# A change to a kernel

A Trainium2 kernel in Tile. Each change is traced through the code before it is run; then its result is given, and at the end why.

## The inputs

From the reference program:

~~~python
D_MODEL = 1024
BATCH = 1
SEQ = 2048
DEPTH = 1
EXPAND = 2
D_MIX = EXPAND * D_MODEL
D_FOURIER = D_MIX // 2
D_GLA = D_MIX - D_FOURIER
N_FOURIER_GROUPS = 4
FOURIER_GROUP = D_FOURIER // N_FOURIER_GROUPS
N_GLA_HEADS = 4
D_GLA_KEY = D_GLA // 2
GLA_HEAD_K = D_GLA_KEY // N_GLA_HEADS
GLA_HEAD_V = D_GLA // N_GLA_HEADS
GATE_RANK = 16
GATE_LOGIT_NORMALIZER = 16.0
CHUNK = 64
EPS = 1e-6
SPLIT_SIZES = (D_FOURIER, D_FOURIER, D_GLA_KEY, D_GLA_KEY, D_GLA, D_GLA, GATE_RANK, GATE_RANK)
D_IN_PROJ = D_FOURIER * 2 + D_GLA_KEY * 2 + D_GLA * 2 + GATE_RANK * 2
kernel_name = "hymba_fnet_bigla_adaln_encoder"
_drawn_inputs = setup_inputs
def setup_inputs(seed: int = 0) -> dict:
    key = jax.random.key(seed)
    ks = jax.random.split(key, 16)
    f32 = jnp.float32
    nrm = lambda k, shape, s: jax.random.normal(k, shape, f32) * s
    return {
        "x": nrm(ks[0], (BATCH, SEQ, D_MODEL), 1.0),
        "c": nrm(ks[1], (BATCH, D_MODEL), 1.0),
        "norm_g": 1.0 + nrm(ks[2], (DEPTH, D_MODEL), 0.02),
        "w_ada": nrm(ks[3], (DEPTH, D_MODEL, 3 * D_MODEL), D_MODEL ** -0.5),
        "b_ada": nrm(ks[4], (DEPTH, 3 * D_MODEL), 0.02),
        "w_in": nrm(ks[5], (DEPTH, D_MODEL, D_IN_PROJ), D_MODEL ** -0.5),
        "w_fmap": nrm(ks[6], (DEPTH, N_FOURIER_GROUPS, FOURIER_GROUP, FOURIER_GROUP), FOURIER_GROUP ** -0.5),
        "w_af": nrm(ks[7], (DEPTH, GATE_RANK, D_GLA_KEY), GATE_RANK ** -0.5),
        "b_af": nrm(ks[8], (DEPTH, D_GLA_KEY), 0.1),
        "w_ab": nrm(ks[9], (DEPTH, GATE_RANK, D_GLA_KEY), GATE_RANK ** -0.5),
        "b_ab": nrm(ks[10], (DEPTH, D_GLA_KEY), 0.1),
        "gla_norm_g": 1.0 + nrm(ks[11], (DEPTH, D_GLA), 0.02),
        "w_out": nrm(ks[12], (DEPTH, D_MIX, D_MODEL), D_MIX ** -0.5),
        "final_g": 1.0 + nrm(ks[13], (D_MODEL,), 0.02),
    }
def setup_inputs(seed=0):
    import zlib
    import numpy as np
    out = dict(_drawn_inputs(seed))
    spreads = {}
    factors = {'norm_g': 3.886, 'b_af': 4.513, 'b_ab': 3.995, 'gla_norm_g': 8.0, 'final_g': 2.733}
    for name, (base, spread) in spreads.items():
        noise = np.random.default_rng([zlib.crc32(name.encode()), seed]).standard_normal(out[name].shape)
        drawn = base * np.exp(spread * noise) if base else spread * noise
        out[name] = __import__('jax').numpy.asarray(drawn.astype(out[name].dtype))
    for name, factor in factors.items():
        out[name] = (out[name] * factor).astype(out[name].dtype)
    return out
~~~

## The kernel

This version passes the check below. Parts that the changes do not touch are left out, as marked.

~~~python
import math
from contextlib import ExitStack
import numpy as np
import concourse.bass as bass
import concourse.bacc as bacc
import concourse.tile as tile
from concourse import mybir
from concourse._compat import with_exitstack
from concourse.bass_utils import run_bass_kernel_spmd
F32 = mybir.dt.float32
F32R = mybir.dt.float32r
BF16 = mybir.dt.bfloat16
U8 = mybir.dt.uint8
AF = mybir.ActivationFunctionType
ALU = mybir.AluOpType
PSUM = bass.MemoryType.PSUM
DRAM = bass.MemoryType.DRAM
P = 128
L = 2048
D = 1024
KT = D // P
NG = 4
WC = 264
EPS = 1e-6
SLOT = {0: (8, None), 8: (9, None), 4: (10, 11), 2: (13, 15), 6: (12, 14),
        5: (1, 5), 3: (0, 4), 1: (3, 7), 7: (2, 6)}
PAIRS = [(0, 8), (1, 2), (3, 4), (5, 6), (7,)]
@with_exitstack
def hybrid_kernel(ctx, tc, i, out):
    nc = tc.nc
    V, S, G, T = nc.vector, nc.scalar, nc.gpsimd, nc.tensor
    def load(dst, src):
        nc.sync.dma_start(dst, src)
    def store(dst, src):
        nc.sync.dma_start(dst, src)
    def split(hi, lo, src):
        S.activation(hi, src, AF.Copy)
        V.tensor_tensor(lo, src, hi.bitcast(F32), ALU.subtract)
    def mm3(ps, terms):
        n = 3 * len(terms)
        k = 0
        for (ah, al, bh, bl) in terms:
            for a, b in ((ah, bh), (ah, bl), (al, bh)):
                T.matmul(ps, a, b, start=(k == 0), stop=(k == n - 1))
                k += 1
    dram = ctx.enter_context(tc.tile_pool(name="dram", bufs=1, space=DRAM))
    qd_ = dram.tile([P, 8, 4, 256], F32, name="q_d")
    kd_ = dram.tile([P, 8, 4, 256], F32, name="k_d")
    vd_ = dram.tile([16, P, 4 * WC], F32, name="v_d")
    rd_ = dram.tile([P, 16, 8, P], F32, name="r_d")
    yd_ = dram.tile([P, 16, 8, P], F32, name="yf_d")
    gd_ = dram.tile([P, L], F32, name="g_d")
    sd_ = dram.tile([16, 2, P, 256], F32, name="sb_d")
    fd_ = dram.tile([P, NG, 1024], F32, name="fold_d")
    gt_ = dram.tile([P, D], F32, name="gate_d")
    wd_ = dram.tile([16, P, D], F32, name="wo_d")
    od_ = dram.tile([16, 2, P, 512], F32, name="ob_d")
    cp = ctx.enter_context(tc.tile_pool(name="const", bufs=1))
    ident = cp.tile([P, P], F32, name="ident")
    ones = cp.tile([P, P], F32, name="ones")
    gs = cp.tile([P, KT], F32, name="gs")
    shift = cp.tile([P, KT], F32, name="shift")
    cact = cp.tile([P, KT], F32, name="cact")
    mhalf = cp.tile([P, 4], F32, name="mhalf")
    gcol = cp.tile([P, KT], F32, name="gcol")
    V.memset(ones[:], 1.0)
    V.memset(mhalf[:], -0.5)
    big = ctx.enter_context(tc.tile_pool(name="big", bufs=8))
    def big_tile(name):
        return big.tile([P, 4096], F32R, tag="big", name=name)
    def big_f32(name):
        return big.tile([P, 4096], F32, tag="big", name=name)
    ph1 = ExitStack()
    wp = ph1.enter_context(tc.tile_pool(name="w", bufs=3, side="right"))
    sp = ph1.enter_context(tc.tile_pool(name="stage", bufs=2, side="right"))
    pj = ph1.enter_context(tc.tile_pool(name="pj", bufs=3, space=PSUM, side="right"))
    fstack = ExitStack()
    up = fstack.enter_context(tc.tile_pool(name="u", bufs=1))
    pf = fstack.enter_context(tc.tile_pool(name="pf", bufs=1, space=PSUM))
    def pj_tile():
        return pj.tile([P, 512], F32, tag="pj", name="pj")
    def load_w_half(src, cols, h, pool=None):
        if pool is None:
            stg = sp.tile([P, 4, WC], F32, tag="wst", name="wst", bufs=1)
        else:
            stg = pool.tile([P, 4, 256], F32, tag="wst0", name="wst", bufs=2)
        load(stg[:, :, 0:cols], src[:, 4 * h:4 * h + 4, :])
        hi = wp.tile([P, 4, WC], F32R, tag="whi", name="whi")
        lo = wp.tile([P, 4, WC], F32R, tag="wlo", name="wlo")
        split(hi[:, :, 0:cols], lo[:, :, 0:cols], stg[:, :, 0:cols])
        return hi, lo
    def load_w(src, cols):
        return [load_w_half(src, cols, h) for h in range(2)]
    def stage_tile():
        return sp.tile([P, 512], F32, tag="st", name="st")
    def evac_q(blk, dst, scale, c, b, ps):
        s = stage_tile()
        S.activation(s[:], ps, AF.Copy, scale=scale)
        store(dst[:, 2 * b:2 * b + 2, 2 * (blk % 2) + c, :], s[:].rearrange("p (a t) -> p a t", a=2))
    hT = []
    with ExitStack() as st_stack:
        st = st_stack.enter_context(tc.tile_pool(name="start", bufs=2))
        ccol = st.tile([P, KT], F32, name="ccol", bufs=1)
        bcol = st.tile([P, KT, 2], F32, name="bcol", bufs=1)
        ng = st.tile([P, KT], F32, name="ng", bufs=1)
# ... lines 106 to 109 left out
        load(gcol[:], i["gla_g"])
        S.activation(cact[:], ccol[:], AF.Silu)
        def new_h(b):
            hT.append(tuple(big_tile(f"hT_{n}{b}")[:].rearrange("p (k t) -> p k t", k=KT) for n in ("hi", "lo")))
            return hT[b]
        def modulate(hi, lo, x, k, n):
            g_, s_ = gs[:, k:k + 1], shift[:, k:k + 1]
            if n != 512 and k in (1, 3, 5, 7):
                V.tensor_scalar(x, x, g_, s_, ALU.mult, ALU.add)
                V.tensor_copy(hi, x)
                V.tensor_tensor(lo, x, hi.bitcast(F32), ALU.subtract)
                return
            S.activation(hi, x, AF.Identity, bias=s_, scale=g_)
            if n == 512:
                rest = st.tile([P, 512], F32, tag="rest", name="rest")
                S.activation(rest[:], hi.bitcast(F32), AF.Identity, bias=s_, scale=-1.0)
                V.scalar_tensor_tensor(lo, x, g_, rest[:], ALU.mult, ALU.add)
            else:
                V.tensor_scalar(x, x, g_, s_, ALU.mult, ALU.add)
                V.tensor_tensor(lo, x, hi.bitcast(F32), ALU.subtract)
        def load_rows(tt):
            xr = st.tile([P, D], F32, tag="xr", name="xr", bufs=2)
            load(xr[:], i["x"][tt * P:(tt + 1) * P, :])
            return xr
        def rms(xr, pin=False):
            ms = st.tile([P, 2], F32, tag="ms", name="ms", bufs=4)
            sq = S.activation(xr[:], xr[:], AF.Square, accum_out=ms[:, 0:1])
            if pin:
                tc.keep_in_program_order(sq)
            G.tensor_scalar(ms[:, 1:2], ms[:, 0:1], 1.0 / D, EPS, ALU.mult, ALU.add)
            rs = st.tile([P, 1], F32, tag="rs", name="rs", bufs=4)
            G.tensor_tensor(rs[:], ms[:, 1:2], mhalf[:, 0:1], ALU.pow)
            return rs
        def load_x(hb):
            b, o = hb // 2, (hb % 2) * 256
            xb = st.tile([P, KT, 256], F32, tag="xb", name="xb", bufs=2)
            load(xb[:], i["xT"][b][:, :, o:o + 256])
            return xb
        def bcast_rstd(pair):
            rb = pf.tile([P, 256], F32, tag="pq", name="rb", bufs=2)
            for t in range(2):
                T.matmul(rb[:, t * P:(t + 1) * P], pair[t][:, 0:1].to_broadcast([P, P]), ident[:],
                         start=True, stop=True)
            return rb
        xt = up.tile([P, KT, 512], F32, tag="U", name="xt")
        ada = [big_f32(f"ada{j}") for j in range(4)]
        fin = big_f32("fold_in")
        fout = big_f32("fold_out")
        tabs = fin[:, 0:1024].rearrange("p (k w) -> p k w", k=2)
        wf = fin[:, 1024:3072].rearrange("p (g k d) -> p g k d", g=NG, k=2)
        def ada_block(j):
            return ada[j // 2][:, (j % 2) * 2048:(j % 2 + 1) * 2048].rearrange("p (k w) -> p k w", k=KT)
        wst0 = []
        def load_wst(h):
            stg = st.tile([P, 4, 256], F32, tag="wst0", name="wst", bufs=2)
            load(stg[:], i["w_in"][0][:, 4 * h:4 * h + 4, :])
            wst0.append(stg)
        for n in range(2):
            load(xt[:, 4 * n:4 * n + 4], i["xT"][0][:, 4 * n:4 * n + 4])
        load(tabs, i["chtab"].rearrange("k p w -> p k w"))
        load(wf[:, 0:2], i["w_fmap"][0:2].rearrange("g (k p) d -> p g k d", p=P))
        load(wf[:, 2:4], i["w_fmap"][2:4].rearrange("g (k p) d -> p g k d", p=P))
        load(ada_block(0), i["w_ada"][0])
        load_wst(0)
        load(ada_block(1), i["w_ada"][1])
        load(ada_block(2), i["w_ada"][2])
        load(ada_block(3), i["w_ada"][3])
        load_wst(1)
        load(ada_block(4), i["w_ada"][4])
        load(ada_block(5), i["w_ada"][5])
        load(ada_block(6), i["w_ada"][6])
        load(ada_block(7), i["w_ada"][7])
        rows = [load_rows(4), load_rows(5)]
        xb = load_x(2)
        def split_wst(h):
            hi = wp.tile([P, 4, WC], F32R, tag="whi", name="whi")
            lo = wp.tile([P, 4, WC], F32R, tag="wlo", name="wlo")
            S.activation(hi[:, :, 0:256], wst0[h][:], AF.Copy)
            KO(V.tensor_tensor(lo[:, :, 0:256], wst0[h][:], hi[:, :, 0:256].bitcast(F32), ALU.subtract))
            w_u0.append((hi, lo))
        p8 = st_stack.enter_context(tc.tile_pool(name="p8", bufs=1, space=PSUM))
        def fold(g):
            for w in range(2):
                ps = p8.tile([P, 2, 256], F32, tag="fold", name="fold")
                for ct in range(2):
                    for k in range(2):
                        T.matmul(ps[:, ct, :], tabs[:, k, w * 256 + ct * P:w * 256 + (ct + 1) * P], wf[:, g, k, :],
                                 start=(k == 0), stop=(k == 1))
                S.activation(fout[:, (2 * g + w) * 512:(2 * g + w + 1) * 512], ps[:].rearrange("p c d -> p (c d)"),
                             AF.Copy)
        KO = tc.keep_in_program_order
        w_u0 = []
        ssum = st.tile([P, 512], F32, tag="ssum", name="ssum", bufs=1)
        for k in range(KT):
# ... lines 204 to 206 left out
            sq = st.tile([P, 512], F32, tag="rest", name="sq")
            S.activation(sq[:], xt[:, k, :], AF.Square)
            KO(V.tensor_tensor(ssum[:], ssum[:], sq[:], ALU.add))
        b1 = st.tile([P, KT], F32, name="b1", bufs=1)
        KO(V.tensor_scalar(b1[:], bcol[:, :, 1], 1.0, None, ALU.add))
        fold(0)
        ss = pf.tile([P, 4], F32, tag="pq", name="ss", bufs=2)
        for t in range(4):
            T.matmul(ss[:, t:t + 1], ssum[:, t * P:(t + 1) * P], ones[:, 0:1], start=True, stop=True)
        ms0 = st.tile([P, 4], F32, name="ms0", bufs=1)
        rs0 = st.tile([P, 4], F32, name="rs0", bufs=1)
        rb0 = st.tile([P, 512], F32, name="rb0", bufs=1)
        accs = {}
        def accum(j):
            wa = ada_block(j)
            acc = accs[j] = st.tile([P, 256], F32, tag="acc", name="acc")
            if False:
                G.tensor_scalar(acc[:], wa[:, 0], cact[:, 0:1], None, ALU.mult)
                for k in range(1, KT):
                    G.tensor_scalar(wa[:, k], wa[:, k], cact[:, k:k + 1], None, ALU.mult)
                    G.tensor_tensor(acc[:], acc[:], wa[:, k], ALU.add)
                return
            KO(V.tensor_scalar(acc[:], wa[:, 0], cact[:, 0:1], None, ALU.mult))
            for k in range(1, KT):
                KO(V.scalar_tensor_tensor(acc[:], wa[:, k], cact[:, k:k + 1], acc[:], ALU.mult, ALU.add))
        hi0, lo0 = new_h(0)
        u_ps = [pj_tile() for _ in range(3)] + [pf.tile([P, 512], F32, tag="mp", name="quad", bufs=2)]
        V.tensor_scalar(ms0[:], ss[:], 1.0 / D, EPS, ALU.mult, ALU.add)
        G.tensor_tensor(rs0[:], ms0[:], mhalf[:], ALU.pow)
        rbp = pf.tile([P, 512], F32, tag="pq", name="rbp", bufs=2)
        for t in range(4):
            T.matmul(rbp[:, t * P:(t + 1) * P], rs0[:, t:t + 1].to_broadcast([P, P]), ident[:], start=True, stop=True)
        S.activation(rb0[:], rbp[:], AF.Copy)
        accum(0)
        split_wst(0)
        fold(1)
        for j in range(KT):
            wa = ada_block(j)
            cps = pf.tile([P, 2], F32, tag="pq", name="cps", bufs=2)
            for w in range(2):
                if j in (2, 4, 6):
                    for k in range(KT):
                        T.matmul(cps[:, w:w + 1], wa[:, k, w * P:(w + 1) * P], cact[:, k:k + 1],
                                 start=(k == 0), stop=(k == KT - 1))
                else:
# ... lines 252 to 254 left out
            KO(V.scalar_tensor_tensor(gs[:, j:j + 1], cps[:, 1:2], b1[:, j:j + 1], ng[:, j:j + 1], ALU.add, ALU.mult))
            g_, s_ = gs[:, j:j + 1], shift[:, j:j + 1]
            hi, lo = hi0[:, j, :], lo0[:, j, :]
            KO(S.activation(hi, xt[:, j, :], AF.Identity, bias=s_, scale=g_))
            rest = st.tile([P, 512], F32, tag="rest", name="rest")
            KO(S.activation(rest[:], hi.bitcast(F32), AF.Identity, bias=s_, scale=-1.0))
            for n in {0: (1,), 1: (3,), 3: (5,), 5: (7,)}.get(j, ()):
                accum(n)
            KO(V.scalar_tensor_tensor(lo, xt[:, j, :], g_, rest[:], ALU.mult, ALU.add))
            if j == 2:
                split_wst(1)
            if j == 5:
                pair = [rms(x, True) for x in rows]
            wh, wl = (x[:, j % 4, 0:256] for x in w_u0[j // 4])
            for t in range(4):
                ts_ = slice(t * P, (t + 1) * P)
                for n, (a, b) in enumerate(((hi[:, ts_], wh), (hi[:, ts_], wl), (lo[:, ts_], wh))):
                    T.matmul(u_ps[t][:, 0:256], a, b, start=(j == 0 and n == 0), stop=(j == KT - 1 and n == 2))
        for g in range(2, NG):
            fold(g)
        for hb in range(2, 8):
            b, o = hb // 2, (hb % 2) * 256
            if hb % 2 == 0:
                new_h(b)
            if hb == 5:
                store(fd_, fout[:].rearrange("p (g w) -> p g w", g=NG))
            if hb > 2:
                rows, xb = [load_rows(2 * hb), load_rows(2 * hb + 1)], load_x(hb)
                pair = [rms(x) for x in rows]
            rb = bcast_rstd(pair)
            if hb == 2:
                for k in range(KT):
                    V.tensor_tensor(xb[:, k], xb[:, k], rb[:], ALU.mult)
            else:
                rbs = st.tile([P, 1, 256], F32, tag="rbs", name="rbs")
                S.activation(rbs[:, 0], rb[:], AF.Copy)
                for n in range(2):
                    xh = xb[:, 4 * n:4 * n + 4]
                    G.tensor_tensor(xh, xh, rbs[:].to_broadcast([P, 4, 256]), ALU.mult)
            for k in range(KT):
                modulate(hT[b][0][:, k, o:o + 256], hT[b][1][:, k, o:o + 256], xb[:, k, :], k, 256)
    def proj_tok(src, cols, evac, w=None, first=0):
        w = w or load_w(src, cols)
        for tt in range(first, 16):
            b, o = tt // 4, (tt % 4) * P
            ps = pj_tile()
            mm3(ps[:, 0:cols],
                [(hT[b][0][:, k, o:o + P], hT[b][1][:, k, o:o + P],
                  w[k // 4][0][:, k % 4, 0:cols], w[k // 4][1][:, k % 4, 0:cols]) for k in range(KT)])
            evac(tt, ps[:, 0:cols])
    def proj_col(src, evac, first=0):
        w = load_w(src, 256)
        for b in range(first, 4):
            for c in range(2):
                ps = pj_tile()
                cs = slice(c * P, (c + 1) * P)
                mm3(ps[:],
                    [(w[k // 4][0][:, k % 4, cs], w[k // 4][1][:, k % 4, cs],
                      hT[b][0][:, k, :], hT[b][1][:, k, :]) for k in range(KT)])
                evac(c, b, ps[:])
    def do_q(blk, dst, scale, first=0):
        proj_col(i["w_in"][blk], lambda c, b, ps: evac_q(blk, dst, scale, c, b, ps), first)
    def do_r(blk):
        def evac(c, b, ps):
            s = stage_tile()
            V.tensor_copy(s[:], ps)
            store(rd_[:, 4 * b:4 * b + 4, 2 * (blk - 12) + c, :], s[:].rearrange("p (a t) -> p a t", a=4))
        proj_col(i["w_in"][blk], evac)
    def do_v(j):
        def evac(tt, ps):
            s = stage_tile()
            S.activation(s[:, 0:WC], ps, AF.Copy)
            store(vd_[tt, :, j * WC:(j + 1) * WC], s[:, 0:WC])
        proj_tok(i["w_v"][j], WC, evac)
    fp = None
    fconst = {}
    def stage1(U, h):
        hs = slice(h * P, (h + 1) * P)
        Tt = fp.tile([P, 8, P], F32, tag="T", name="T")
        r, t, c = math.sqrt(0.5), math.tan(math.pi / 8), math.cos(math.pi / 8)
        def X(a, b=None):
            return U[:, a:(a + 1 if b is None else b), hs]
        def W(a, b=None):
            return Tt[:, a:(a + 1 if b is None else b), :]
        def add(o, a, b):
            V.tensor_tensor(o, a, b, ALU.add)
        def sub(o, a, b):
            V.tensor_tensor(o, a, b, ALU.subtract)
        def fma(o, a, s, b):
            V.scalar_tensor_tensor(o, a, s, b, ALU.mult, ALU.add)
        def fms(o, a, s, b):
            V.scalar_tensor_tensor(o, a, s, b, ALU.mult, ALU.subtract)
        add(W(0, 8), X(0, 8), X(8, 16))
        sub(X(0, 8), X(0, 8), X(8, 16))
# ... lines 349 to 383 left out
    def fold_maps(g):
        stg = fp.tile([P, 2, 2, 256], F32, tag="T", name="wmst")
        load(stg[:].rearrange("p w c d -> p (w c d)"), fd_[:, g, :])
        wm = fp.tile([P, 2, 2, 2, 256], F32R, tag="wm", name="wm")
        for w in range(2):
            split(wm[:, 0, :, w, :], wm[:, 1, :, w, :], stg[:, w])
        return wm
    def gate_sums():
        acc = fp.tile([P, D], F32, tag="T", name="gacc")
        load(acc[:], i["b_gate"])
        for k in range(KT):
            wa = fp.tile([P, D], F32, tag=("gp", "PQ")[k % 2], name="gwa")
            load(wa[:], i["w_gate"][k * P:(k + 1) * P, :])
            V.scalar_tensor_tensor(acc[:], wa[:], cact[:, k:k + 1], acc[:], ALU.mult, ALU.add)
        return acc
    def gate_row(acc):
        g = fp.tile([P, D], F32, tag="gp", name="gate")
        for h in range(2):
            ps = pf.tile([P, 512], F32, tag="mp", name="gps", bufs=2)
            tc.keep_in_program_order(T.matmul(ps[:], ones[:], acc[:, h * 512:(h + 1) * 512], start=True, stop=True))
            S.activation(g[:, h * 512:(h + 1) * 512], ps[:], AF.Copy)
        store(gt_, g[:])
    def scale_out_weights(ks):
        g = fp.tile([P, D], F32, tag="gp", name="gater")
        load(g[:], gt_)
        for k in ks:
            w = fp.tile([P, 2, D], F32, tag="PQ", name="wos")
            load(w[:], i["w_out"][k * P:(k + 2) * P, :].rearrange("(a p) d -> p a d", p=P))
            for a in range(2):
                if k < 8:
                    G.tensor_tensor(w[:, a], w[:, a], g[:], ALU.mult)
                else:
                    V.scalar_tensor_tensor(w[:, a], w[:, a], gcol[:, k + a - 8:k + a - 7], g[:], ALU.mult, ALU.mult)
            store(wd_[k:k + 2].rearrange("a p d -> p a d"), w[:])
    def fourier(g, U, Z):
# ... lines 419 to 422 left out
        for pair in PAIRS:
            np_ = len(pair)
            PQ = fp.tile([P, 2, 2, 2, 2, P], F32R, tag="PQ", name="PQ")
            for j, l1 in enumerate(pair):
                a, bq = SLOT[l1]
                gp = fp.tile([P, 2, 2, 256], F32R, tag="gp", name="gp")
                if l1 == 0:
                    split(gp[:, 0, 0, :], gp[:, 1, 0, :], U[:, a, :])
                else:
                    tt = fp.tile([P, 2, 2, 256], F32, tag="T", name="tw")
                    c_, s_, n_ = (tw[:, l1 - 1, q:q + 1] for q in range(3))
                    if l1 == 8:
                        V.tensor_scalar(tt[:, 0, 0, :], U[:, a, :], c_, None, ALU.mult)
                        V.tensor_scalar(tt[:, 0, 1, :], U[:, a, :], s_, None, ALU.mult)
                    else:
                        V.tensor_scalar(tt[:, 1, 0, :], U[:, a, :], c_, None, ALU.mult)
                        V.tensor_scalar(tt[:, 1, 1, :], U[:, a, :], s_, None, ALU.mult)
                        V.scalar_tensor_tensor(tt[:, 0, 0, :], U[:, bq, :], n_, tt[:, 1, 0, :], ALU.mult, ALU.add)
                        V.scalar_tensor_tensor(tt[:, 0, 1, :], U[:, bq, :], c_, tt[:, 1, 1, :], ALU.mult, ALU.add)
                    split(gp[:, 0], gp[:, 1], tt[:, 0])
                pq = pf.tile([P, 2, 2, P], F32, tag="pq", name="pq", bufs=2)
                for ct in range(2):
                    cs = slice(ct * P, (ct + 1) * P)
                    terms = [(gp[:, 0, 0, cs], gp[:, 1, 0, cs], thi[:, 128:384], tlo[:, 128:384])]
                    if l1 != 0:
                        terms.append((gp[:, 0, 1, cs], gp[:, 1, 1, cs], thi[:, 0:256], tlo[:, 0:256]))
                    mm3(pq[:, ct].rearrange("p a t -> p (a t)"), terms)
                split(PQ[:, 0, :, :, j, :], PQ[:, 1, :, :, j, :], pq[:])
            def terms_of(w, q, dt):
                ds_ = slice(dt * P, (dt + 1) * P)
                res = []
                for ct in range(2):
                    if np_ == 2:
                        m = [PQ[:, hl, ct, q, :, :] for hl in range(2)]
                    else:
                        m = [PQ[:, hl, ct, :, 0, :] for hl in range(2)]
                    res.append((wm[:, 0, ct, w, ds_], wm[:, 1, ct, w, ds_], m[0], m[1]))
                return res
            for dt in range(2):
                zv = Z[:, dt, :].rearrange("p (l s) -> p s l", s=16)
                A = pf.tile([P, 2, 2, P], F32, tag="mp", name="mapA", bufs=2)
# ... lines 464 to 475 left out
                cm = fp.tile([P, 4, 2, P], F32, tag="T", name="cm")
                S.activation(cm[:, 0, 0:np_, :], bv, AF.Copy)
                V.tensor_tensor(cm[:, 1, 0:np_, :], av, cm[:, 0, 0:np_, :], ALU.add)
                V.tensor_tensor(cm[:, 2, 0:np_, :], av, cm[:, 0, 0:np_, :], ALU.subtract)
                V.tensor_tensor(z1, z1, cm[:, 1, 0:np_, :], ALU.mult)
                V.tensor_tensor(z2, z2, cm[:, 2, 0:np_, :], ALU.mult)
        for dt in range(2):
            store(yd_[:, :, 2 * g + dt, :], Z[:, dt, :].rearrange("p (s t) -> p s t", t=P))
    def do_u(g, w=None):
        U = up.tile([P, 16, 256], F32, tag="U", name="U")
        def evac(tt, ps):
            S.activation(U[:, tt, :], ps, AF.Copy)
        if g == 0:
            for t in range(4):
                evac(t, u_ps[t][:, 0:256])
        proj_tok(i["w_in"][g], 256, evac, w, 4 if g == 0 else 0)
        return U
    def do_z(g):
        Z = fp.tile([P, 2, L], F32, tag="Z", name="Z")
        def evac(c, b, ps):
            S.activation(Z[:, c, b * 512:(b + 1) * 512], ps, AF.Silu)
        proj_col(i["w_in"][4 + g], evac)
        return Z
    others = [[lambda: do_q(8, qd_, P ** -0.5), lambda: do_q(9, qd_, P ** -0.5)],
              [lambda: do_q(10, kd_, 1.0), lambda: do_q(11, kd_, 1.0)],
              [lambda: do_v(0), lambda: do_v(1)],
              [lambda: do_v(2), lambda: do_v(3)]]
    for g in range(NG):
        U = do_u(g, w_u0 if g == 0 else None)
        if fp is None:
            fp = fstack.enter_context(tc.tile_pool(name="f", bufs=1))
            thi = fp.tile([P, 384], F32R, name="thi")
            tlo = fp.tile([P, 384], F32R, name="tlo")
            tw = fp.tile([P, 8, 3], F32, name="tw")
            tt = fp.tile([P, 384], F32, tag="T", name="tabstg")
# ... lines 511 to 514 left out
        Z = do_z(g)
        fourier(g, U, Z)
        if g == 0:
            acc = gate_sums()
        if g in (1, 2):
            scale_out_weights(([4, 6, 8], [10, 12, 14])[g - 1])
        for f in others[g]:
            f()
        if g == 0:
            gate_row(acc)
            scale_out_weights([0, 2])
    fstack.close()
    gc = ctx.enter_context(tc.tile_pool(name="gconst", bufs=1))
    pg = ctx.enter_context(tc.tile_pool(name="pg", bufs=1, space=PSUM))
    gb = ph1.enter_context(tc.tile_pool(name="gback", bufs=1, side="right"))
    wab = [gc.tile([P, 512], F32R, name="wabf"), gb.tile([P, 512], F32R, name="wabb")]
    reset = gc.tile([P, 512], BF16, name="reset", bufs=1)
    mask = gc.tile([P, 256], U8, name="mask", bufs=1)
    V.memset(reset[:], 1.0)
    V.memset(reset[:].rearrange("p (c j) -> p c j", j=64)[:, :, 0:1], 0.0)
    with tc.tile_pool(name="ginit", bufs=1) as gi:
        sel = gi.tile([P, 2], F32, name="sel")
        load(sel[:], i["sel"])
        mf = gi.tile([P, 256], F32, name="mf")
        load(mf[:], i["mask"])
        V.tensor_copy(mask[:], mf[:])
        for h in range(2):
            cs = slice(h * 512, (h + 1) * 512)
            wst = gi.tile([P, 512], F32, name="wabs")
            load(wst[:], i["w_ab"][:, cs])
            hi = gi.tile([P, 512], F32R, name="wabhi")
            lo = gi.tile([P, 512], F32, name="wablo")
            split(hi[:], lo[:], wst[:])
            V.tensor_scalar(lo[:], lo[:], sel[:, 0:1], None, ALU.mult)
            V.scalar_tensor_tensor(wab[h][:], hi[:].bitcast(F32), sel[:, 1:2], lo[:], ALU.mult, ALU.add)
        for q in range(4):
            gl = gi.tile([P, 4, 32], F32, name="gl")
            load(gl[:], vd_[4 * q:4 * q + 4, :, D:D + 32].rearrange("s p c -> p s c"))
            g3 = gi.tile([P, 4, 3, 32], F32, name="g3")
            for j in range(3):
                V.tensor_copy(g3[:, :, j, :], gl[:])
            ps = pg.tile([P, 512], F32, tag="tr", name="gtr")
            for t in range(4):
                T.transpose(ps[0:96, t * P:(t + 1) * P], g3[:, t].rearrange("p a c -> p (a c)"), ident[:])
            gt = gi.tile([P, 512], F32, name="gt")
            S.activation(gt[0:96, :], ps[0:96, :], AF.Copy)
            V.tensor_copy(gt[96:128, :].rearrange("p (a t) -> p a t", a=4),
                          ones[96:128, :].rearrange("p (a t) -> p a t", a=1).to_broadcast([32, 4, P]))
            store(gd_[:, q * 512:(q + 1) * 512], gt[:])
    gp_ = ctx.enter_context(tc.tile_pool(name="gla", bufs=2))
    def gates(blk):
        gf = gp_.tile([P, 256], F32, name="gf", bufs=1)
        load(gf[:], gd_[:, blk * 256:(blk + 1) * 256])
        gt = gp_.tile([P, 256], F32R, tag="gt", name="gt")
        S.activation(gt[:], gf[:], AF.Copy)
        V.tensor_tensor(gt[32:64, :], gf[32:64, :], gt[32:64, :].bitcast(F32), ALU.subtract)
        return gt
    def pin_exp_ln(ins):
        with tc.issue_after(ins):
            S.preload_act_table_set("natural_log_exp_and_others")
    def prework(d, blk, hp, gt):
        qi = gp_.tile([P, 512], F32, tag="qi", name="qi")
        load(qi[:], qd_[:, blk, 2 * hp:2 * hp + 2, :].rearrange("p h t -> p (h t)"))
        ki = gp_.tile([P, 512], F32, tag="ki", name="ki")
        load(ki[:], kd_[:, blk, 2 * hp:2 * hp + 2, :].rearrange("p h t -> p (h t)"))
        lg = pg.tile([P, 512], F32, tag="lg", name="lg")
# ... lines 581 to 583 left out
        a = gp_.tile([P, 512], F32, tag="pa", name="pa", bufs=1)
        b = gp_.tile([P, 512], F32, tag="pb", name="pb", bufs=1)
        ab = S.activation(a[:], lg[:], AF.Abs)
        if d == 1 and blk == 7 and hp == 0:
            pin_exp_ln(ab.ins)
        S.activation(a[:], a[:], AF.Exp, scale=-1.0)
        S.activation(a[:], a[:], AF.Ln, bias=1.0)
        V.scalar_tensor_tensor(a[:], lg[:], 0.0, a[:], ALU.min, ALU.subtract)
        if d == 0:
            V.tensor_tensor_scan(b[:], reset[:], a[:], 0.0, ALU.mult, ALU.add)
# ... lines 594 to 598 left out
        sm = gp_.tile([P, 6, 8], F32, tag="sm", name="sm")
# ... lines 600 to 602 left out
        S.activation(eref, ref, AF.Exp, scale=1.0 / 16)
        V.tensor_tensor(b8, b8, sm[:, 0, :, None].to_broadcast([P, 8, 64]), ALU.subtract)
        S.activation(a[:], b[:], AF.Exp, scale=1.0 / 16)
        V.tensor_copy(ekl, a8[:, :, ls])
# ... lines 607 to 612 left out
        Q = gp_.tile([P, 4, 192], F32, tag="Q", name="Q")
        K = gp_.tile([P, 4, 192], F32, tag="K", name="K")
        def slots(X):
            return X[:].rearrange("p g (c j) -> p g c j", j=64)
        def four(x):
            return x[:].rearrange("p (g c j) -> p g c j", c=2, j=64)
        def bc(x):
            return x.rearrange("p (g c o) -> p g c o", c=2, o=1).to_broadcast([P, 4, 2, 64])
# ... lines 621 to 624 left out
        def eb(c):
            return e2[:, :, c:c + 1].to_broadcast([P, 4, 64])
# ... lines 627 to 629 left out
    def scores(d, pre, s):
        qi, ki, Q, K, _ = pre
        ps = pg.tile([P, 2, 192], F32, tag="sc", name="sc")
        kof, qof = (0, 128) if d == 0 else (64, 0)
        for h in range(2):
            g = 2 * h + s
            c0 = h * 256 + s * P
            T.matmul(ps[:, h, 0:128], ki[:, c0:c0 + P], qi[:, c0:c0 + P], start=True, stop=True)
            T.matmul(ps[:, h, 128:192], K[:, g, kof:kof + P], Q[:, g, qof:qof + 64], start=True, stop=True)
        return ps
    def update(d, pre, s, v, state, first):
        K, dec = pre[3], pre[4]
        kof = 64 if d == 0 else 0
        tp = pg.tile([P, 512], F32, tag="tr", name="ktr")
        kth = gp_.tile([P, 2, P], F32R, tag="kth", name="kth", bufs=1)
        ktl = gp_.tile([P, 2, P], F32R, tag="ktl", name="ktl", bufs=1)
# ... lines 646 to 648 left out
        up_ = pg.tile([P, 2, 256], F32, tag="big", name="upd", bufs=2)
        for h in range(2):
            hs = slice(h * 256, (h + 1) * 256)
            mm3(up_[:, h, :], [(kth[:, h, :], ktl[:, h, :], v[0][:, hs], v[1][:, hs])])
        for h in range(2):
# ... lines 654 to 659 left out
    def load_v(sc, hp):
        v = gp_.tile([P, 512], F32, tag="v", name="v", bufs=2)
        load(v[:], vd_[sc, :, hp * 512:(hp + 1) * 512])
        vh = gp_.tile([P, 512], F32R, tag="vh", name="vh")
        vl = gp_.tile([P, 512], F32R, tag="vl", name="vl")
        S.activation(vh[:], v[:], AF.Copy)
        G.tensor_tensor(vl[:], v[:], vh[:].bitcast(F32), ALU.subtract)
        return vh, vl
    def states():
        return [gp_.tile([P, 2, 256], F32, tag=f"state{h}", name=f"state{h}", bufs=1) for h in range(2)]
    st_b = states()
    gt_next = gates(7)
    for blk in range(7, -1, -1):
# ... lines 673 to 675 left out
        for hp in range(2):
            pre = prework(1, blk, hp, gt)
            for s in (1, 0):
# ... lines 679 to 681 left out
                sb = gp_.tile([P, 2, P], F32, tag="S", name="sb")
                S.activation(sb[:], ps[:, :, 0:128], AF.Copy)
                V.tensor_copy(sb[64:128, :, 0:64], ps[64:128, :, 128:192])
                store(sd_[sc, hp], sb[:].rearrange("p h t -> p (h t)"))
                if sc != 15:
                    ob = pg.tile([P, 2, 256], F32, tag="big", name="ob", bufs=2)
# ... lines 688 to 690 left out
                    obs = gp_.tile([P, 512], F32, tag="o", name="obs")
                    S.activation(obs[:], ob[:].rearrange("p h t -> p (h t)"), AF.Copy)
                    store(od_[sc, hp], obs[:])
                if sc != 0:
# ... lines 695 to 697 left out
    def core_fwd(sc, pre, st_f):
        s = sc % 2
        os_ = []
        for hp in range(2):
            v = load_v(sc, hp)
            sb = gp_.tile([P, 2, P], F32, tag="S", name="sf")
# ... lines 704 to 707 left out
            sh = gp_.tile([P, 2, P], F32R, tag="sh", name="sh", bufs=1)
            sl = gp_.tile([P, 2, P], F32R, tag="sl", name="sl", bufs=1)
            split(sh[:], sl[:], sb[:])
            on = pg.tile([P, 2, 256], F32, tag="big", name="on", bufs=2)
            for h in range(2):
                hs = slice(h * 256, (h + 1) * 256)
                for k, (a_, b_) in enumerate(((sh, v[0]), (sh, v[1]), (sl, v[0]))):
                    T.matmul(on[:, h, :], a_[:, h, :], b_[:, hs], start=(k == 0), stop=(sc == 0 and k == 2))
                if sc != 0:
                    T.matmul(on[:, h, :], pre[hp][2][:, 2 * h + s, 0:128], st_f[hp][:, h, :],
                             start=False, stop=True)
            o = gp_.tile([P, 512], F32, tag="o", name="o")
            onf = on[:].rearrange("p h t -> p (h t)")
# ... lines 721 to 724 left out
            else:
                V.tensor_copy(o[:], onf)
            os_.append(o)
        return os_
    st_f = states()
# ... lines 730 to 734 left out
    def split_out_weights(j, stages):
        hi, lo = big_tile(f"wo_hi{j}"), big_tile(f"wo_lo{j}")
        wo.append((hi, lo))
        for m in range(4):
            w = stages[m % len(stages)]()
            load(w, wd_[4 * j + m])
            cs = slice(m * D, (m + 1) * D)
            S.activation(hi[:, cs], w, AF.Copy)
            (G if m in (1, 3) else V).tensor_tensor(lo[:, cs], w, hi[:, cs].bitcast(F32), ALU.subtract)
    def st_io():
        return op.tile([P, D], F32, tag="io", name="wot", bufs=1)[:]
    def st_w(tag):
        pool = sp if tag == "wst" else wp
        def make():
            t = pool.tile([P, 4 * WC], F32, tag=tag, name="wot", **({"bufs": 1} if tag == "wst" else {}))
            return t[:, 0:D]
        return make
# ... lines 752 to 754 left out
    op = ctx.enter_context(tc.tile_pool(name="out", bufs=2, side="right"))
    po = ctx.enter_context(tc.tile_pool(name="po", bufs=3, space=PSUM, side="right"))
    def st_io2():
        return op.tile([P, D], F32, tag="io2", name="wot", bufs=1)[:]
    def rstd(ss, n, width):
        r = op.tile([P, 4], F32, tag="rstd", name="rstd", bufs=4)
        G.tensor_scalar(r[:, 0:n], ss, 1.0 / width, EPS, ALU.mult, ALU.add)
        G.tensor_tensor(r[:, 0:n], r[:, 0:n], mhalf[:, 0:n], ALU.pow)
        return r
    def load_sr(sc):
        sr = op.tile([P, 8, P], F32, tag="sr", name="sr", bufs=1)
        load(sr[:], rd_[:, sc])
        pin_exp_ln(S.activation(sr[:], sr[:], AF.Silu).ins)
        return sr
    def tail_fwd(sc, os_, sr):
        halves = []
        for hp in range(2):
            o = os_[hp]
            ss = op.tile([P, 2], F32, tag="ss", name="ss", bufs=4)
            for h in range(2):
                jk = op.tile([P, 256], BF16, tag="jk", name="jk", bufs=1)
                S.activation(jk[:], o[:, h * 256:(h + 1) * 256], AF.Square, accum_out=ss[:, h:h + 1])
            r = rstd(ss[:], 2, 256)
            for h in range(2):
                V.tensor_scalar(o[:, h * 256:(h + 1) * 256], o[:, h * 256:(h + 1) * 256], r[:, h:h + 1], None,
                                ALU.mult)
            tp = pg.tile([P, 4, P], F32, tag="tr", name="otr")
# ... lines 782 to 785 left out
            hi = op.tile([P, 4, P], F32R, tag="ghi", name="ghi", bufs=3)
            lo = op.tile([P, 4, P], F32R, tag="glo", name="glo", bufs=3)
            split(hi[:], lo[:], y)
            halves.append((hi, lo))
        return halves
    def load_yf(sc):
        yf = []
        for hp in range(2):
            y = op.tile([P, 4, P], F32, tag="y", name="y", bufs=1)
            load(y[:], yd_[:, sc, 4 * hp:4 * hp + 4, :])
            hi = op.tile([P, 4, P], F32R, tag="fhi", name="fhi", bufs=3)
            lo = op.tile([P, 4, P], F32R, tag="flo", name="flo", bufs=2)
            split(hi[:], lo[:], y[:])
            yf.append((hi, lo))
        return yf
    def out_tile(sc, ygh, yf=None):
        ys = (yf or load_yf(sc)) + ygh
        x = op.tile([P, D], F32, tag="io", name="xr", bufs=1)
        load(x[:], i["x"][sc * P:(sc + 1) * P, :])
        ps = [po.tile([P, 512], F32, tag="po", name="po") for _ in range(2)]
        ss = op.tile([P, 2], F32, tag="ss", name="ss", bufs=4)
        def products(k, n, first, last):
            j, m = divmod(k, 4)
            yh, yl = (t[:, m, :] for t in ys[j])
            for a, lows in ((yh, (0, 1)), (yl, (0,))):
                for h in n:
                    cs = slice(m * D + h * 512, m * D + (h + 1) * 512)
                    for q in lows:
                        T.matmul(ps[h][:], a, wo[j][q][:, cs], start=(first and a is yh and q == 0),
                                 stop=(last and a is yl))
        def residual(n):
            xs = x[:, n * 512:(n + 1) * 512]
            V.tensor_tensor(xs, xs, ps[n][:], ALU.add)
            S.activation(ps[n][:], xs, AF.Square, accum_out=ss[:, n:n + 1])
        if sc == 15:
            for k in range(12):
                products(k, (0, 1), k == 0, False)
            for n in range(2):
                for k in range(12, 16):
                    products(k, (n,), False, k == 15)
                residual(n)
        else:
# ... lines 828 to 832 left out
        r = rstd(ss[:, 0:1], 1, D)
        for cs in ((slice(0, 512), slice(512, D)) if sc == 15 else (slice(0, D),)):
            V.scalar_tensor_tensor(x[:, cs], x[:, cs], r[:, 0:1], fg[:, cs], ALU.mult, ALU.mult)
            (S if cs.start else nc.sync).dma_start(out[sc * P:(sc + 1) * P, cs], x[:, cs])
    sr = load_sr(0)
    yf = load_yf(0)
    split_out_weights(3, [st_io2, st_io])
    fg = op.tile([P, D], F32, tag="io2", name="fg", bufs=1)
    load(fg[:], i["final_g"])
    pending = None
    for sc in range(16):
        if sc:
            os_ = core_fwd(sc, pre, st_f)
        if sc % 2 and sc != 15:
            gt = gates(sc // 2 + 1)
            pre = [prework(0, sc // 2 + 1, hp, gt) for hp in range(2)]
        if pending is not None:
            out_tile(*pending)
        yg = tail_fwd(sc, os_, sr if sc == 0 else load_sr(sc))
        pending = (sc, yg, yf if sc == 0 else None)
    out_tile(*pending)
def _tables():
# ... lines 855 to 865 left out
    t = np.arange(P)
    mask = ((t[:, None] // 64 == t[None, :] // 64) & (t[:, None] <= t[None, :])).astype(np.float32)
    sel = np.zeros((P, 2))
    lo_rows = (t >= 64) & (t < 96) | (t == 97)
    sel[lo_rows, 0] = 1
    sel[~lo_rows & (t < 97), 1] = 1
    f = lambda z: np.ascontiguousarray(z, dtype=np.float32)
    return {"seqtab": f(seq), "tw": f(tw), "chtab": f(ch), "mask": np.concatenate([mask, mask], axis=1),
            "sel": f(sel), "ident": np.eye(P, dtype=np.float32)}
def kernel(x, c, norm_g, w_ada, b_ada, w_in, w_fmap, w_af, b_af, w_ab, b_ab, gla_norm_g, w_out, final_g):
    A = lambda z: np.ascontiguousarray(np.asarray(z))
    x, c, norm_g, w_ada, b_ada, w_in, w_fmap = map(A, (x, c, norm_g, w_ada, b_ada, w_in, w_fmap))
    w_af, b_af, w_ab, b_ab, gla_norm_g, w_out, final_g = map(
        A, (w_af, b_af, w_ab, b_ab, gla_norm_g, w_out, final_g))
    f32 = x.dtype
    col = lambda z, n: A(z.reshape(n, P).T)
    ins = _tables()
    ins["x"] = A(x[0])
# ... lines 884 to 886 left out
    ins["gla_g"] = col(gla_norm_g[0], KT)
    ss = w_ada[0, :, 0:2 * D].reshape(KT, P, 2, KT, P)
    ins["w_ada"] = A(ss.transpose(3, 1, 0, 2, 4).reshape(KT, P, KT, 256))
    ins["w_gate"] = A(w_ada[0, :, 2 * D:])
    ins["b_col"] = A(b_ada[0, 0:2 * D].reshape(2, KT, P).transpose(2, 1, 0))
    bg = np.zeros((P, D), f32)
    bg[0] = b_ada[0, 2 * D:]
    ins["b_gate"] = bg
    win = w_in[0]
    nov = np.concatenate([win[:, 0:3072], win[:, 4096:5120]], axis=1)
    ins["w_in"] = A(nov.reshape(KT, P, 16, 256).transpose(2, 1, 0, 3))
    wv = np.concatenate([win[:, 3072:4096], win[:, 5120:5152]], axis=1)
    ins["w_v"] = A(wv.reshape(KT, P, 4, WC).transpose(2, 1, 0, 3))
# ... lines 900 to 908 left out
    ins["w_out"] = w_out[0]
    ins["final_g"] = A(np.broadcast_to(final_g[None, :], (P, D)))
    nc = bacc.Bacc("TRN2", target_bir_lowering=False, num_devices=1, dynamic_dma_scratch_size=1024)
    aps, arrays = {}, {}
    for n, a in ins.items():
        arrays[f"in_{n}"] = a
        aps[n] = nc.dram_tensor(f"in_{n}", a.shape, mybir.dt.from_np(a.dtype), kind="ExternalInput").ap()
    o = nc.dram_tensor("out_0_dram", (L, D), F32, kind="ExternalOutput").ap()
# ... lines 917 to 921 left out
~~~

## The check

Each version is built for the chip and then run in the instruction-level simulator with its race detector on. The run must end, and the outputs must be finite and agree with the reference within bounds. A version can fail by a data race, a semaphore race, a deadlock, NaN or inf, wrong values, a read of memory that it has not written, or a refusal by the build. The simulator fills memory that was never written with NaN and refuses most reads of bytes that still belong to an earlier tile. Tile gives a tile its slot at its first write; tiles of one tag take their slots in the order in which the code first writes them, while other ready work may be reordered; a deadlock over slots is found when the kernel is built.

## Change 1, to the kernel above

~~~diff
--- before.py
+++ after.py
@@ -152,9 +152,19 @@
                          start=True, stop=True)
             return rb
         xt = up.tile([P, KT, 512], F32, tag="U", name="xt")
-        ada = [big_f32(f"ada{j}") for j in range(4)]
+        ada = [big_f32(f"ada{j}") for j in range(3)]
         fin = big_f32("fold_in")
         fout = big_f32("fold_out")
+        wq = big_tile("wq")[:].rearrange("p (a k w) -> p a k w", a=2, k=KT)
+        wqst = []
+        def load_wq(h):
+            stg = st.tile([P, 4, 256], F32, tag="xr", name="wqst", bufs=2)
+            load(stg[:], i["w_in"][8][:, 4 * h:4 * h + 4, :])
+            wqst.append(stg)
+        def split_wq(h):
+            hi, lo = (wq[:, a, 4 * h:4 * h + 4] for a in range(2))
+            S.activation(hi, wqst[h][:], AF.Copy)
+            G.tensor_tensor(lo, wqst[h][:], hi.bitcast(F32), ALU.subtract)
         tabs = fin[:, 0:1024].rearrange("p (k w) -> p k w", k=2)
         wf = fin[:, 1024:3072].rearrange("p (g k d) -> p g k d", g=NG, k=2)
         def ada_block(j):
@@ -173,14 +183,13 @@
         load_wst(0)
         load(ada_block(1), i["w_ada"][1])
         load(ada_block(2), i["w_ada"][2])
+        load_wq(0)
         load(ada_block(3), i["w_ada"][3])
         load_wst(1)
         load(ada_block(4), i["w_ada"][4])
         load(ada_block(5), i["w_ada"][5])
-        load(ada_block(6), i["w_ada"][6])
-        load(ada_block(7), i["w_ada"][7])
-        rows = [load_rows(4), load_rows(5)]
-        xb = load_x(2)
+        load_wq(1)
+        hi0, lo0 = new_h(0)
         def split_wst(h):
             hi = wp.tile([P, 4, WC], F32R, tag="whi", name="whi")
             lo = wp.tile([P, 4, WC], F32R, tag="wlo", name="wlo")
@@ -220,16 +229,10 @@
         def accum(j):
             wa = ada_block(j)
             acc = accs[j] = st.tile([P, 256], F32, tag="acc", name="acc")
-            if False:
-                G.tensor_scalar(acc[:], wa[:, 0], cact[:, 0:1], None, ALU.mult)
-                for k in range(1, KT):
-                    G.tensor_scalar(wa[:, k], wa[:, k], cact[:, k:k + 1], None, ALU.mult)
-                    G.tensor_tensor(acc[:], acc[:], wa[:, k], ALU.add)
-                return
             KO(V.tensor_scalar(acc[:], wa[:, 0], cact[:, 0:1], None, ALU.mult))
             for k in range(1, KT):
                 KO(V.scalar_tensor_tensor(acc[:], wa[:, k], cact[:, k:k + 1], acc[:], ALU.mult, ALU.add))
-        hi0, lo0 = new_h(0)
+        q_ps = [pf.tile([P, 512], F32, tag=t, name="q0", bufs=2) for t in ("mp", "pq")]
         u_ps = [pj_tile() for _ in range(3)] + [pf.tile([P, 512], F32, tag="mp", name="quad", bufs=2)]
         V.tensor_scalar(ms0[:], ss[:], 1.0 / D, EPS, ALU.mult, ALU.add)
         G.tensor_tensor(rs0[:], ms0[:], mhalf[:], ALU.pow)
@@ -261,8 +264,17 @@
             for n in {0: (1,), 1: (3,), 3: (5,), 5: (7,)}.get(j, ()):
                 accum(n)
             KO(V.scalar_tensor_tensor(lo, xt[:, j, :], g_, rest[:], ALU.mult, ALU.add))
+            if j == 1:
+                split_wq(0)
+                ada.append(big_f32("ada3"))
+                load(ada_block(6), i["w_ada"][6])
+                load(ada_block(7), i["w_ada"][7])
             if j == 2:
                 split_wst(1)
+            if j == 3:
+                split_wq(1)
+                rows = [load_rows(4), load_rows(5)]
+                xb = load_x(2)
             if j == 5:
                 pair = [rms(x, True) for x in rows]
             wh, wl = (x[:, j % 4, 0:256] for x in w_u0[j // 4])
@@ -270,6 +282,12 @@
                 ts_ = slice(t * P, (t + 1) * P)
                 for n, (a, b) in enumerate(((hi[:, ts_], wh), (hi[:, ts_], wl), (lo[:, ts_], wh))):
                     T.matmul(u_ps[t][:, 0:256], a, b, start=(j == 0 and n == 0), stop=(j == KT - 1 and n == 2))
+            for c in range(2):
+                cs = slice(c * P, (c + 1) * P)
+                for n, (a, b) in enumerate(((wq[:, 0, j, cs], hi), (wq[:, 1, j, cs], hi), (wq[:, 0, j, cs], lo))):
+                    T.matmul(q_ps[c][:], a, b, start=(j == 0 and n == 0), stop=(j == KT - 1 and n == 2))
+        for c in range(2):
+            evac_q(8, qd_, P ** -0.5, c, 0, q_ps[c][:])
         for g in range(2, NG):
             fold(g)
         for hb in range(2, 8):
@@ -496,7 +514,7 @@
             S.activation(Z[:, c, b * 512:(b + 1) * 512], ps, AF.Silu)
         proj_col(i["w_in"][4 + g], evac)
         return Z
-    others = [[lambda: do_q(8, qd_, P ** -0.5), lambda: do_q(9, qd_, P ** -0.5)],
+    others = [[lambda: do_q(8, qd_, P ** -0.5, 1), lambda: do_q(9, qd_, P ** -0.5)],
               [lambda: do_q(10, kd_, 1.0), lambda: do_q(11, kd_, 1.0)],
               [lambda: do_v(0), lambda: do_v(1)],
               [lambda: do_v(2), lambda: do_v(3)]]
~~~

### Trace

1. The hunks, in order.
- H1: `ada` drops to three tiles at the start; a new `wq` (tag "big", F32R, viewed [P, 2, 8, 256]); `load_wq` stages [P, 4, 256] F32 under tag "xr", bufs=2; `split_wq` writes hi on ScalarE and lo on GpSimd.
- H2: `load_wq(0)` and `load_wq(1)` are added; the loads of ada blocks 6 and 7, `rows` and `xb` leave; `new_h(0)` moves up.
- H3: the `if False` block goes; `q_ps` adds two PSUM tiles [P, 512] F32, one of tag "mp" and one of tag "pq", bufs=2.
- H4: j == 1 splits wq half 0, creates `ada3` and loads blocks 6 and 7; j == 3 splits half 1 and loads `rows` and `xb`.
- H5: six matmuls per j into `q_ps[c]`; after the loop `evac_q(8, qd_, ..., c, 0, q_ps[c][:])`.
- H6: `do_q(8, ...)` starts at b = 1.

2. Tag "xr". The stage tile holds 4 × 256 × 4 = 4096 bytes per partition, and `xr` [P, 1024] F32 holds 4096, so the slot size is unchanged. First writes run wqst0, wqst1, row 4, row 5. wqst0 is last read in `split_wq(0)` at j = 1 and wqst1 in `split_wq(1)` at j = 3, on the line just before `rows = [load_rows(4), load_rows(5)]`. Both slots are free for the rows, which `rms` reads at j = 5.

3. Who writes `wq` before it is read? `wq[:, a, 0:4]` is written at j = 1 and `wq[:, a, 4:8]` at j = 3. The new matmuls read `wq[:, 0, j, cs]` and `wq[:, 1, j, cs]` at the end of every trip.
- j = 0: reads k = 0. No `split_wq` has been traced yet, since the first call is under `if j == 1`. The read precedes any write of `wq` in program order.
- j = 1 to 3: read k = 1..3, written at j = 1 earlier in the body.
- j = 4 to 7: read k = 4..7, written at j = 3.
The sibling weights differ: `split_wst(0)` is called before the loop, so `w_u0[0]` exists at j = 0. No such call exists for `wq` in the printed lines before the loop. At j = 0 the six matmuls therefore use a tile with no earlier write, which by the slot rule has no slot yet. In program order the j = 1 split comes after this read, so the dependency runs read then write. This is a certain fault: the bytes are unwritten or belong to another tile.

4. Tag "pq" has two slots. First writes in code order:
- `ss`: read by `V.tensor_scalar(ms0[:], ss[:], ...)`, then free.
- `rbp`: read by `S.activation(rb0[:], rbp[:], AF.Copy)`, then free.
- `cps` of j = 0: read for shift (lines 252 to 254 are left out) and for `gs[:, 0:1]`, then free.
- `q_ps[1]`: first written at the end of j = 0 and held until `evac_q` after j = 7.
- `cps` of j = 1..7: these rotate through the one remaining slot. Each is released by its own `gs` line, which needs nothing from `q_ps[1]`.
- `rb` at hb = 2: comes after the evacuation.
With slots taken from a free pool at first write, no cycle forms here.

5. Tag "mp" has two slots. `u_ps[3]` is first written at j = 0, t = 3, and `q_ps[0]` just after. `q_ps[0]` is freed by `evac_q`, and `u_ps[3]` by `do_u(0)`. The next "mp" tiles are `mapA` in `fourier`, which is later than both. Bank count: pj 3, pq 2, mp 2, fold 1, giving 8. A "pq" slot already took a full bank, so the total does not grow.

6. Tag "big" has eight slots. First writes in code order: `fin`, `ada0` (blocks 0, 1), `ada1` (2, 3), `ada2` (4, 5), `fout` at `fold(0)`, `hi0` and `lo0` at j = 0, which makes seven. `wq` is the eighth, at j = 1 by its write. `ada3` is the ninth, at j = 1, and needs a release.
- `ada0` is last read by `accum(1)`, called at j = 0 through `{0: (1,), ...}`. For j = 0 and j = 1 the `cps` matmuls take the `else` branch, which is left out. The printed `wa` reads are only for j in (2, 4, 6).
- On the printed lines `ada0` is free after j = 0, so `ada3` can get a slot. Block 6 is read at j = 6 and block 7 by `accum(7)` at j = 5, both after the load.
- After the loop: ada1, ada2, ada3 and wq are free, and `fin` is free after `fold(3)`. Live tiles are fout, hi0 and lo0. hb = 2 and hb = 4 add four tiles, making seven. `fout` is stored at hb = 5, and hb = 6 adds two, making eight.
The count fits. The one open item is that `wq` has readers before its allocating write. Whether the build meets that as a refusal or a slot cycle is something the Trainium skill does not say.

7. The load of `ada3` waits on the sync queue for its slot. Behind it in code order come the loads of `rows` and `xb`. The release of `ada0` depends on `accum(1)`, whose block 1 was loaded earlier, so nothing behind it in the queue feeds it.

8. Operand legality. `G.tensor_tensor(lo, wqst[h][:], hi.bitcast(F32), ALU.subtract)` has only SBUF operands, all starting at partition 0, with an F32R output. The Trainium skill, "PSUM — Partial Sum Buffer", bars GpSimd from PSUM only and limits one matmul output to one bank of 512 fp32. The new matmuls have lhsT [128, 128], rhs [128, 512] and out [128, 512], which is exactly one bank. Each `q_ps[c]` is its own tile and bank, with `start` on j = 0, n = 0 only. The page warns that a second start in the same bank clears an open group's bits; the `cps` starts land in the other "pq" slot, so they do not.

9. Values, apart from step 3. The terms (wh, hi), (wl, hi), (wh, lo) are the three products of `mm3` in another order. `evac_q` with blk = 8, b = 0 stores `qd_[:, 0:2, c, :]`, the part that `do_q(8, ..., 1)` now skips. A question remains over the rstd scale: `hi0` is formed from `xt`, and `rb0` has no printed reader. If `xt` is scaled at all, it happens in the left-out lines, and the u matmuls use the same `hi` and `lo`. This is not decided by printed lines and is not counted.

10. The removed `if False` block traced no instruction, so no wait goes with it. Moving `new_h(0)` changes no first write.

11. Ranking. Space and slot counts close in steps 2, 4, 5 and 6. The fault of step 3 is certain on every schedule: at j = 0 TensorE reads `wq[:, 0, 0, cs]` and `wq[:, 1, 0, cs]` before `split_wq(0)` writes them. A build-time stop over the slotless tile is possible, but it rests on builder behaviour that is not shown. NaN in `qd_` would come later than the read itself. The forecast is a read of memory never written under the name `wq`.

Verdict before the run: it reads memory that it has not written, or goes out of bounds (chance of passing: 3 in 100).

### Result

The version read memory that it had not written, or went out of bounds.

~~~text
RuntimeError: Attempt to read data for sbuf tensor wq_116 (id: 22) accessed memory that's uninitialized
~~~

## Trying a fix

Step 3 found this: the tensor `wq_116` of the message is `wq`, read by the first `q_ps` matmuls at j = 0. The repair must put `split_wq(0)` before that read; inside the j = 0 trip it keeps the `big` first-write order.

~~~diff
--- before.py
+++ after.py
@@ -265,6 +265,7 @@
                 accum(n)
             KO(V.scalar_tensor_tensor(lo, xt[:, j, :], g_, rest[:], ALU.mult, ALU.add))
+            if j == 0:
+                split_wq(0)
             if j == 1:
-                split_wq(0)
                 ada.append(big_f32("ada3"))
                 load(ada_block(6), i["w_ada"][6])
~~~

Half 0 of `wq` is now written before the matmuls of j = 0 to 3, and half 1 at j = 3 before those of j = 4 to 7. `wq` stays the eighth `big` tile, after `hi0` and `lo0`; `ada3` still follows at j = 1 and takes the slot of `ada0`. The staging load is queued before the loop and waits on nothing in it. What remains is a fault that the first one hid, in the held `pq` slot or in left-out lines; that looks unlikely. Chance of passing: 85 in 100.

The patched version passed the check.

The run confirms the cause and the one-line move: half 0 of `wq` is written before its first reader, and no hidden fault showed in the check. The patched version was not run on a chip. The patch cures the fault and keeps the whole of the change, with `ada3` still made at j = 1. By the code, the line directly after `split_wst(0)`, ahead of the loop, is another place for `split_wq(0)`.

## Why change 1 failed

The rule that decides the case comes from the code's program order: a read with no earlier write of the tile has no producer to wait for, and a write traced later is only ordered behind that read. The blamed lines are new. Their siblings, the weights `w_u0[0]`, were protected by `split_wst(0)` before the loop.

By the code a chip would be harmed too (not run): stale SBUF bytes would stand in for the weights of 128 of the 1024 contraction rows summed into `qd_[:, 0:2, c, :]`.

The trace in hindsight. Step 3 decided it, and it holds.

The failing run settles the doubt of steps 6 and 11: the build neither refused the tile read before its first write nor found a slot cycle, and the simulator stopped at the read. Step 4 (readers of `cps`), step 6 (the last reader of `ada0`) and step 9 (the rstd scale of `xt`) rested partly on left-out lines. The patched version keeps those lines, so its pass closes them for the check only. The trace named no second fault.

To carry over. When a change adds a tile that is filled in slices at chosen trips of a loop and read at index j on every trip, list for each j, starting at j = 0, which call has already written that slice in program order. Every slice must be written, in program order, before its first read, whichever trip that read is in.
